# A change to a kernel

A Trainium2 kernel in raw Bass. Each change is traced through the code before it is run; then its result is given, and at the end why.

## The inputs

From the reference program:

~~~python
D_MODEL = 1024
BATCH = 1
SEQ = 256
DEPTH = 2
GRID_W = 64
CTX_LEN = 256
N_MIXERS = 2
N_RET_LAYERS = (DEPTH + 1) // 2
N_DIFF_LAYERS = DEPTH // 2
RET_HEADS = 4
RET_DK = D_MODEL // RET_HEADS
RET_DV = 2 * RET_DK
RET_CHUNK = 128
RET_IN = 2 * RET_HEADS * RET_DK + 3 * RET_HEADS * RET_DV
DIFF_HEADS = 8
DIFF_D = D_MODEL // (2 * DIFF_HEADS)
DIFF_Q_BLOCK = 128
FFN_HIDDEN = ((8 * D_MODEL // 3 + 127) // 128) * 128
CONV_W = 3
ROPE_BASE = 10000.0
EPS = 1e-6
DEPTH_2 = 1
HEAD_DIM = 64
N_HEADS_A = 8
N_HEADS_B = 8
D_A = N_HEADS_A * HEAD_DIM
D_B = N_HEADS_B * HEAD_DIM
N_IDX_HEADS = 8
IDX_DIM = 64
D_RNN = 512
N_RNN_BLOCKS = 8
RNN_BLOCK = D_RNN // N_RNN_BLOCKS
CONV_WIDTH = 4
LRU_C = 8.0
D_FF = 4 * D_MODEL
MOBA_BLOCK = 256
MOBA_TOPK = 3
DSA_MAX_TOPK = 256
Q_BLOCK = 128
N_BUCKETS = 32
MAX_DISTANCE = 128
N_BRANCHES = 3
N_ATTN_HEADS = N_HEADS_A + N_HEADS_B
NEG = -1e30
D_IN = sum(IN_SPLITS)
IN_OFFSETS = tuple(int(o) for o in np.cumsum(IN_SPLITS)[:-1])
def setup_inputs(seed=0):
    out = dict(first_inputs(seed))
    for name, value in second_inputs(seed + 1).items():
        if name != "x":
            out[name + "_2"] = value
    return out
def setup_inputs(seed=0):
    import zlib
    import numpy as np
    out = dict(_drawn_inputs(seed))
    spreads = {}
    factors = {'diff_lq1': 2.963,
     'diff_lk1': 4.29,
     'diff_lq2': 2.922,
     'diff_lk2': 3.953,
     'ffn_conv_b': 5.168,
     'b_r_2': 8.0,
     'b_i_2': 4.522}
    for name, (base, spread) in spreads.items():
        noise = np.random.default_rng([zlib.crc32(name.encode()), seed]).standard_normal(out[name].shape)
        drawn = base * np.exp(spread * noise) if base else spread * noise
        out[name] = __import__('jax').numpy.asarray(drawn.astype(out[name].dtype))
    for name, factor in factors.items():
        out[name] = (out[name] * factor).astype(out[name].dtype)
    return out
~~~

## The kernel

This version passes the check below. Parts that the changes do not touch are left out, as marked.

~~~python
import math
from contextlib import ExitStack
import numpy as np
import concourse.bass as bass
from concourse import mybir
ALU = mybir.AluOpType
ACT = mybir.ActivationFunctionType
AX = mybir.AxisListType
F32 = mybir.dt.float32
F32R = mybir.dt.float32r
BF16 = mybir.dt.bfloat16
P = 128
D = 1024
KD = D // P
SEQ, CTX = 256, 256
# ... lines 16 to 20 left out
FT = FH // P
DH, DD = 8, 64
# ... lines 23 to 28 left out
UNIT = 1024
# ... lines 30 to 104 left out
class Track:
    def __init__(self, eng):
        self.eng, self.n, self.i, self.per, self.start, self.last = eng, {}, None, {}, {}, None
# ... lines 108 to 110 left out
    def mark(self, ins, sem):
        ins.then_inc(sem, 1)
        self.n[sem.name] = self.n.get(sem.name, 0) + 1
        self.last = sem
    def settle(self):
        if self.last is not None:
            self.eng.wait_ge(self.last, self.value(self.last))
# ... lines 118 to 140 left out
def ds(i, n):
    return slice(i, i + n) if isinstance(i, int) else bass.ds(i, n)
def build(nc, a, out):
    ctx = ExitStack()
    with ctx:
        def sb(name, shape, dt=F32):
            return ctx.enter_context(nc.sbuf_tensor(name, shape, dt))
# ... lines 148 to 151 left out
        raw = sb("raw", [P, SLOTS, UNIT])
        wh = sb("wh", [P, SLOTS, UNIT], F32R)
        wl = sb("wl", [P, SLOTS, UNIT], F32R)
        uh = sb("uh", [P, KD, TOK], F32R)
        ul = sb("ul", [P, KD, TOK], F32R)
        ah = sb("ah", [P, SLOTS, TOK], F32R)
        al = sb("al", [P, SLOTS, TOK], F32R)
        c32 = sb("cvec", [P, KD, 32])
        picks = sb("pick", [P, 76])
        res = sb("res", [P, 4, D])
        junk = sb("junk", [P, D], BF16)
        ident = sb("ident", [P, P])
        kdif = sb("kdif", [P, 256])
        adas = sb("adas", [P, 2, 256])
        rows = sb("rows", [P, 5, P])
        gcol = sb("gcol", [P, 113])
        fcol = sb("fcol", [P, 104])
        fcol2 = sb("fcol2", [P, 88])
        mcol = sb("mcol", [P, 2, 2, 48])
        bcol = sb("bcol", [P, 96])
        acol = sb("acol", [P, 2, 8])
        st = sb("st", [P, 72])
        lgt = sb("lgt", [P, 5, 12])
        lamt = sb("lamt", [P, 8])
        lamq = sb("lamq", [P, 4, DD])
        epsc = sb("epsc", [P, 1])
        spare = sb("spare", [1, 1])
        ARENA = 79 * 256
        arena = sb("arena", [P, ARENA])
        ps = ctx.enter_context(nc.psum_tensor("ps", [P, 8, 512], F32))
# ... lines 182 to 210 left out
        aring = area(71, 2, UNIT)
# ... lines 212 to 222 left out
        ah8, al8 = (v[:, :, :].rearrange("p j (k n) -> p (j k) n", k=2) for v in (ah, al))
# ... lines 224 to 229 left out
        dpt = area(60, 2, 4, SEQ)
        dy = area(38, 2, 2, P)
# ... lines 232 to 271 left out
        def blocks_of(nt, half, mine):
            if nt == 4:
                return [(b, c, half * 4 + b, c) for b in (2 * mine, 2 * mine + 1) for c in range(2)]
            return [(mine, c, half * 4 + 2 * mine + c, 0) for c in range(2)]
# ... lines 276 to 281 stand in the diff
        hi_done = sem("hi_done")
        lo_done = sem("lo_done")
        ak_hi, ak_lo = sem("ak_hi"), sem("ak_lo")
        unit_used = sem("unit_used")
# ... lines 286 to 288 left out
        act_own = sem("act_own")
        vec_own = sem("vec_own")
# ... lines 291 to 334 left out
        dscored, dmax_ready = sem("dscored"), sem("dmax_ready")
        dexp_done, dprob_ready = sem("dexp_done"), sem("dprob_ready")
        dprob_turned, dpt_ready = sem("dprob_turned"), sem("dpt_ready")
        dvalued, drms_done, dy_ready = sem("dvalued"), sem("drms_done"), sem("dy_ready")
        dy_turned, dyt_hi, dyt_lo = sem("dy_turned"), sem("dyt_hi"), sem("dyt_lo")
# ... lines 340 to 462 left out
        def _(pe):
            S, G, A = Count(), Count(), Count()
# ... lines 465 to 470 left out
            def three(o, lh, ll, rh, rl, first, last):
# ... lines 472 to 539 left out
            def turn_rows(batch, n, loads):
                pe.wait_ge(rows_loaded[batch], 16 * loads)
                begin_row()
                pe.transpose(ps[:, main, 0:n], rows[0:n, batch, :], ident[0:n, 0:n]).then_inc(turned, 1)
# ... lines 544 to 645 left out
            def turn_gate(q, half):
                pe.wait_ge(ada_taken, 5 + q)
                pe.transpose(ps[0:16, half + 3, 256:256 + P], gate_cols, ident[:, :]).then_inc(gate_turned, 1)
# ... lines 649 to 692 left out
            for h in range(RH):
# ... lines 694 to 719 left out
                for j in dense_tokens(side):
# ... lines 721 to 724 left out
                    elif j == 1:
# ... lines 726 to 729 left out
                    elif j == 2:
# ... lines 731 to 736 left out
                for j in dense_tokens(main):
# ... lines 738 to 740 left out
                    elif j == 1:
# ... lines 742 to 744 left out
                for j in dense_tokens(side):
# ... lines 746 to 750 left out
                    elif j == 1:
# ... lines 752 to 770 left out
            last = G.now()
            G.next()
            for s, j in project_rows(main, 0):
                if (s, j) == (0, 0):
                    pe.wait_ge(emptied, last)
                    attend(pb, BWD_READS, (0, 1), side)
                elif (s, j) == (0, 2):
                    pe.wait_ge(gated, 4 * RH - 1)
                    attend(pb, BWD_READS, (2, 3), side)
                elif (s, j) == (1, 1):
                    pe.wait_ge(gated, 4 * RH)
                    turn_y(0, side)
                elif (s, j) == (1, 2):
# ... lines 784 to 812 left out
            for i in range(11):
# ... lines 814 to 822 left out
                elif i in (4, 6, 8):
                    pe.wait_ge(ada_taken, 10 + i // 2)
                elif i == 9:
                    mods_emptied(9)
                for j in dense_features(half):
# ... lines 828 to 831 left out
                    elif i in (3, 5, 7) and j == 2:
                        turn_mods(6 + i // 2, other)
                    elif i == 8 and j == 1:
# ... lines 835 to 852 left out
            def project_parts(x_half, c_half):
# ... lines 854 to 874 left out
                for tiles in ((0, 1), (2, 3)):
                    for j in range(SLOTS):
# ... lines 877 to 884 left out
                        elif j == SLOTS - 1:
# ... lines 886 to 892 left out
            heads_v = 4 - heads_q
            def turn_qk(i):
                pe.wait_ge(qk_rot, RH + i + 1)
                for h in range(2):
                    for t in range(2):
                        pe.transpose(ps[:, heads_q, h * SEQ + t * P:h * SEQ + (t + 1) * P], dqk[:, t, h * P:(h + 1) * P], ident[:, :])
                for h in range(2):
                    for t in range(4):
                        mm = pe.transpose(ps[:, heads_q + 1 + h, t * P:(t + 1) * P],
                                          dqk[:, t, 256 + h * P:256 + (h + 1) * P], ident[:, :])
                mm.then_inc(dqk_turned, 1)
            def score(i, h, t):
# ... lines 905 to 938 stand in the diff
            values_group = [0]
            def project_qk(i):
                g = G.next()
                if i:
                    pe.wait_ge(dqkt_ready, i)
                    if i > 1:
                        pe.wait_ge(dpt_ready, 2 * i - 2)
# ... lines 946 to 965 left out
            def project_v(i):
                g = G.next()
                if i:
                    pe.wait_ge(dexp_done, 4 * i)
                else:
                    pe.wait_ge(emptied, g - 1)
                for j in units():
                    for k in range(2):
                        f = 2 * j + k
                        for t in range(4):
                            mm = three(ps[:, heads_v + t, 0:256],
# ... lines 977 to 982 left out
            def attend_early(p, j):
                if j == 0:
                    if p:
                        values(p - 1)
                    score(p, 0, 0)
                elif j == 1:
                    score(p, 0, 1)
                    if p:
                        turn_dy(p - 1)
                elif j == 2:
                    score(p, 1, 0)
                    score(p, 1, 1)
            def project_heads():
                G.next()
                pe.wait_ge(dqkt_ready, DH // 2)
                pe.wait_ge(dpt_ready, DH - 2)
                for s in range(2):
# ... lines 1000 to 1012 stand in the diff
                                                   wh[:, j, c * 512:(c + 1) * 512], wl[:, j, c * 512:(c + 1) * 512], k == 0, k == KD - 1)
                                if 1 in z:
                                    mm.then_inc(unit_used, 1)
                                elif j == 3:
                                    mm.then_inc(rows_done, 1)
                                if not apart:
                                    yield k
            for i in range(DH // 2):
                for j in project_qk(i):
                    if i:
                        attend_early(i - 1, j)
                    elif j == 2:
                        pe.wait_ge(y_gated, 8)
                        turn_part(10, norm_b[1][2:4], heads_v)
                for j in project_v(i):
                    if j == 1:
                        turn_qk(i)
                    elif i and j == 2:
# ... lines 1031 to 1047 stand in the diff
                G.enter(i, 2)
                step_features(SEQ, fresh=True)
                step_features(SEQ)
            S.leave(5)
            G.leave(5)
# ... lines 1053 to 1075 left out
            def head_rows(h):
                return slice(64 * (h % 2), 64 * (h % 2) + 64), h // 2
            def turn_keys(half):
                for t in range(2):
                    mm = pe.transpose(ps[:, half, t * P:(t + 1) * P], ki2[:, t, :], ident[:, :])
# ... lines 1081 to 1088 left out
            def recurrent_gates(half):
                pe.wait_ge(mix_loaded, 64)
                pe.wait_ge(xcv_ready, 1)
                for z in range(2):
                    for b in range(8):
                        r, m = slice(64 * (b % 2), 64 * (b % 2) + 64), b // 2
# ... lines 1095 to 1106 left out
            def turn_probabilities(n, half):
                pe.wait_ge(prob_ready, n + 1)
                e = lg[:, n % 2, :]
                for x in range(4):
                    o = (x % 2) * SEQ
                    pe.transpose(ps[:, half + x // 2, o:o + P], e[:, 1024 + x * P:1024 + (x + 1) * P], ident[:, :])
                    pe.transpose(ps[:, half + x // 2, o + P:o + SEQ], e[:, x * SEQ:x * SEQ + P], ident[:, :])
                    mm = pe.transpose(ps[:, half + 2, x * P:(x + 1) * P], e[:, x * SEQ + P:(x + 1) * SEQ], ident[:, :])
# ... lines 1115 to 1143 left out
            for j, o in mix_step("f"):
# ... lines 1145 to 1147 left out
                elif j == 2:
# ... lines 1149 to 1156 left out
            for j, o in mix_step("f"):
# ... lines 1158 to 1160 left out
                elif j == 1:
                    pe.wait_ge(keys_ready, 1)
                    turn_probabilities(1, o)
                elif j == 2:
                    attend_values(1, o + 3)
            pe.wait_ge(yab_lo, 2)
            for j, o in mix_step("f"):
# ... lines 1168 to 1170 left out
                elif j == 2:
# ... lines 1172 to 1183 left out
            for j, o in mix_step("t"):
# ... lines 1185 to 1187 left out
                elif j == 2:
# ... lines 1189 to 1191 left out
            for j, o in mix_step("t"):
# ... lines 1193 to 1195 left out
                elif j == 2:
# ... lines 1197 to 1199 left out
            for j, o in mix_step("t"):
# ... lines 1201 to 1203 left out
                elif j == 1:
# ... lines 1205 to 1211 left out
            def rows_by_tile(half, lh8, ll8, kt, first, last, done):
                base = S.next() * SLOTS
                for t in range(2):
                    for j in range(SLOTS):
                        pe.wait_ge(lo_done, base + j + 1)
                        for c in range(2):
                            mm = three(ps[:, half + 2 * t + c, :], lh8[:, kt + j, t * P:(t + 1) * P], ll8[:, kt + j, t * P:(t + 1) * P],
                                       wh[:, j, c * 512:(c + 1) * 512], wl[:, j, c * 512:(c + 1) * 512],
                                       first and j == 0, last and j == SLOTS - 1)
                        if t:
                            mm.then_inc(unit_used, 1)
                        elif j == SLOTS - 1:
                            mm.then_inc(done, 1)
                        yield t, j
            def turn_merged(t, half):
                pe.wait_ge(merged, t + 1)
                for f in range(KD):
                    mm = pe.transpose(ps[:, half + 2 * t + f // 4, (f % 4) * P:(f % 4 + 1) * P],
                                      mg[:, 2 * t + f // 4, (f % 4) * P:(f % 4 + 1) * P], ident[:, :])
                mm.then_inc(mg_turned, 1)
            for kt in (0, 4):
                pe.wait_ge(yab_lo, 2 + kt // 2)
                hb = open_group()
                step_down(lambda t: hb + 2 * t, range(2), True, True, late=False, kt=kt, src=(ah8, al8))
# ... lines 1236 to 1246 left out
            for t, j in rows_by_tile(half, ctx_h, ctx_l, 0, True, False, wo_rows):
                if (t, j) == (0, 0):
                    turn_merged(1, 4 - half)
                elif (t, j) == (0, 3):
# ... lines 1251 to 1263 left out
        def _(act):
# ... lines 1265 to 1269 left out
            def split(size=UNIT, late=None, n=0, units=range(SLOTS)):
                s = W.next() if units[-1] == SLOTS - 1 else W.now()
                if late:
                    A.next()
                for j in units:
                    act.wait_ge(raw_loaded[j], s * 32 + 160)
                    if not (isinstance(s, int) and s == 0):
                        act.wait_ge(unit_used, s * SLOTS + (j - SLOTS + 1))
                    T.mark(act.activation(wh[:, j, 0:size], raw[:, j, 0:size], ACT.Copy), hi_done)
                    if late:
                        T.mark(act.activation(ah[:, j, 0:n], late(j), ACT.Copy), ak_hi)
# ... lines 1281 to 1295 left out
            def keep_ada(n, bank):
# ... lines 1297 to 1299 left out
                T.mark(act.activation(adas[:, n % 2, :], ps[:, bank, 0:256], ACT.Copy), ada_kept)
            def row_square(src, t, square, root, done):
                T.settle()
                T.mark(act.activation(junk[:, :], src, ACT.Square, scale=float(D) ** -0.5,
                                      accum_out=st[:, square + t:square + t + 1]), act_own)
                T.settle()
                T.mark(act.activation(st[:, root + t:root + t + 1], st[:, square + t:square + t + 1], ACT.Sqrt, bias=epsc[:, 0:1]), done)
            def apply_even(p, j, hb, x, k):
# ... lines 1308 to 1312 left out
                T.mark(act.activation(x[:, f, :], normed_out(hb, f), ACT.Identity, scale=acol[:, k, f:f + 1], bias=shift(k, f)), act_own)
                T.settle()
                act.wait_ge(part_odd, SLOTS * p + j + 1)
                T.mark(act.activation(uh[:, f:f + 2, k * SEQ:(k + 1) * SEQ], x[:, f:f + 2, :], ACT.Copy), part_hi)
            def split_rows(part, s, units):
                W.next() if units[-1] == SLOTS - 1 else None
                step = S_RETO + RH * part + s
                for j in units:
                    act.wait_ge(raw_loaded[j], step * 32 + 160)
                    act.wait_ge(unit_used, step * SLOTS + (j - SLOTS + 1))
# ... lines 1323 to 1328 stand in the diff
                        waits(t)
                    if T.last is not None:
                        T.settle()
                    T.mark(act.activation(junk[:, 0:width], src(t), ACT.Square, scale=float(width) ** -0.5,
                                          accum_out=st[:, cols[0] + t:cols[0] + t + 1]), act_own)
                T.settle()
                n = len(tiles)
                return act.activation(st[:, cols[1] + tiles[0]:cols[1] + tiles[0] + n],
                                      st[:, cols[0] + tiles[0]:cols[0] + tiles[0] + n], ACT.Sqrt, bias=epsc[:, 0:1])
            def norm_rows(nt, part):
# ... lines 1339 to 1342 left out
                for t in tiles:
                    if t % 2:
                        T.mark(act.activation(xn[:, t, :], res[:, t, :], ACT.Copy, scale=st[:, 8 + t:9 + t]), xn_act)
            rms_parts = [0]
            def prep(nt):
                norms[0] += 1
                act.wait_ge(acol_ready, norms[0])
                for half in range(2):
                    hb = group_full()
                    for b, c, f, k in blocks_of(nt, half, 0):
                        T.mark(act.activation(normed_block(nt, half, b, c), ps[:, hb + b, c * 256:(c + 1) * 256],
                                              ACT.Identity, scale=acol[:, k, f:f + 1], bias=shift(k, f)), act_own)
                    T.settle()
                    u, x = parts_of(uh, nt, half)
                    T.mark(act.activation(u[:, 0:2, :], x[:, 0:2, :], ACT.Copy), u_high)
                    halves[0] += 1
                    act.wait_ge(u_half, halves[0])
                    T.mark(act.activation(u[:, 2:4, :], x[:, 2:4, :], ACT.Copy), act_evac)
            def start_late(src, n, done):
# ... lines 1362 to 1365 left out
                for j in range(SLOTS):
                    T.mark(act.activation(ah[:, j, 0:n], src(j), ACT.Copy), ak_hi)
# ... lines 1368 to 1393 left out
            T.mark(act.activation(lgt[:, 2, :], lgt[:, 1, :], ACT.Exp, scale=-1.0), lg_exp)
            act.wait_ge(const_loaded, 16)
            act.wait_ge(lg_ready, 1)
            def take_qkt(n, half):
                act.wait_ge(qkt_turned, n + 1)
                T.mark(act.activation(qkt[:, 2 * (n % 2), :], ps[:, half, :], ACT.Copy), qkt_act)
            def take_y(n, half):
                act.wait_ge(y_turned, n + 1)
                h, o = n // 2, (n % 2) * SEQ
                T.mark(act.activation(yt[:, 4 * h:4 * h + 2, o:o + SEQ], ps[:, half, :].rearrange("p (f n) -> p f n", f=2), ACT.Copy), yt_act)
            def rms_attended(n, half):
                act.wait_ge(attended, n + 1)
                c = 16 + 6 * (n % 2)
                for t in range(2):
                    T.settle()
                    T.mark(act.activation(junk[:, 0:RDV], ps[:, half + t, :], ACT.Square, scale=float(RDV) ** -0.5,
                                          accum_out=st[:, c + t:c + t + 1]), act_own)
                T.settle()
                T.mark(act.activation(st[:, c + 2:c + 4], st[:, c:c + 2], ACT.Sqrt, bias=epsc[:, 0:1]), gate_rms)
            def keep_mods(q, half):
                act.wait_ge(ada_added, q + 1)
                act.wait_ge(ada_turned, 4 + q)
                T.mark(act.activation(adas[:, 0, :], ps[:, half + 3, 0:256], ACT.Copy), mods_kept)
            def keep_gate(q, half):
# ... lines 1418 to 1422 left out
                T.mark(act.activation(grow, ps[0:16, half + 3, 256:256 + P], ACT.Copy), gate_kept)
# ... lines 1424 to 1427 left out
            for h in range(RH):
# ... lines 1429 to 1440 left out
                T.mark(act.activation(qk[:, 2:4, :], ps[:, hb + 2:hb + 4, :], ACT.Copy), act_evac)
                split(units=range(3, 4))
                for z in range(2):
                    T.mark(act.activation(dec[:, z, :], kdist[:, z, :], ACT.Exp,
                                          scale=lgt[:, 4, h + 4 * z:h + 4 * z + 1]), (act_own, decay_exp)[z])
# ... lines 1446 to 1456 left out
                T.mark(act.activation(vres[:, 0:2, :], ps[:, hb:hb + 2, :], ACT.Copy), act_evac)
# ... lines 1458 to 1511 left out
            def project(source, n, after):
# ... lines 1513 to 1515 left out
                with act.Fori(0, 4) as i:
# ... lines 1517 to 1519 left out
                    split(UNIT, lambda j: source(i * 4 + (6 + j)), n)
# ... lines 1521 to 1545 left out
            def read_ffn(ft, n):
                p = par.base % 2
                hb = step_full()
                for m in range(2):
                    T.mark(act.activation(lin[:, p, m, 0:n], ps[:, hb + 2 + m, 0:n], ACT.Identity,
                                          scale=conv_col(n, ft + (FT + m)), bias=conv_col(n, ft + (3 * FT + m))),
                           (act_own, ffn_lin)[m])
# ... lines 1553 to 1555 left out
            for i in range(11):
# ... lines 1557 to 1565 left out
                elif i in (3, 5, 7):
# ... lines 1567 to 1569 left out
                elif i == 8:
# ... lines 1571 to 1573 left out
                elif i < 10:
                    split()
                else:
                    split(units=range(0, 3))
                    start_late(lambda j: hid[:, j, :], TOK, first + 2)
                    split(units=range(3, 4))
                read_ffn(2 * i, TOK)
# ... lines 1581 to 1586 stand in the diff
            split(units=range(0, 1))
            for n in (4, 5):
                square_h(n)
            split(units=range(1, 3))
# ... lines 1591 to 1604 left out
            T.mark(act.activation(lamt[:, 2:4], lamt[:, 0:2], ACT.Exp), lam_exp)
            heads_q = 4 * (par.base % 2)
            heads_v = 4 - heads_q
            def take_qk():
                step_full()
                T.mark(act.activation(dqk[:, 2:4, 256:512], ps[:, heads_q + 2:heads_q + 4, 256:512], ACT.Copy), act_evac)
            def take_v(i):
                step_full()
                T.mark(act.activation(dvs[i % 2][:, 0:2, :], ps[:, heads_v:heads_v + 2, 0:256], ACT.Copy), act_evac)
            def take_turned(i):
                act.wait_ge(dqk_turned, i + 1)
# ... lines 1616 to 1622 stand in the diff
                    T.mark(act.activation(dpr[:, h, 2 * c + t, :], ps[:, b + c, :], ACT.Exp, bias=st[:, 40 + o:41 + o],
                                          accum_out=st[:, 48 + o:49 + o]), (act_own, dexp_done)[c])
# ... lines 1625 to 1643 stand in the diff
                    rms_values(p - 1)
                split(size, units=range(0, 1))
                exponents(p, 0, 0)
                if p:
                    take_dy(p - 1)
                exponents(p, 0, 1)
                split(size, units=range(1, 2))
                exponents(p, 1, 0)
                exponents(p, 1, 1)
                split(size, units=range(2, 4))
            split(512)
            for i in range(DH // 2):
                if i:
                    attend_early(i - 1, 512)
                take_qk()
                split(units=range(0, 2))
                take_turned(i)
                split(units=range(2, 3))
                if i:
                    for h in range(2):
# ... lines 1664 to 1675 stand in the diff
            prep(2)
            first = par.now()
            with act.Fori(0, 5) as i:
                for c, n in ((W, 2), (S, 2), (par, 2), (F, 2)):
                    c.enter(i, n)
                T.enter(i, {hi_done: 8, act_evac: 2, act_own: 2, ffn_lin: 2})
# ... lines 1682 to 1686 left out
                c.leave(5)
            T.leave(5)
            split(units=range(0, 3))
            start_late(lambda j: hid2[:, j, :], SEQ, first + 2)
# ... lines 1691 to 1696 stand in the diff
            def read_half(dst):
                hb = step_full()
                T.mark(act.activation(dst[:, 0:2, :], ps[:, hb:hb + 2, 0:SEQ], ACT.Copy), act_evac)
            def read_values(dst):
                hb = step_full()
                T.mark(act.activation(dst, ps[:, hb, :], ACT.Copy), act_evac)
            def read_gate(c):
# ... lines 1704 to 1706 left out
                T.mark(act.activation(gates3[c // 2][:, :, c % 2, :], ps[:, hb:hb + 2, :], ACT.Tanh, scale=0.5), act_evac)
            def softmax(n, wide):
# ... lines 1709 to 1711 left out
                for x in range(4) if wide else range(4, 8):
                    c0, w = (x * SEQ, SEQ) if x < 4 else (1024 + (x - 4) * P, P)
                    T.mark(act.activation(e[:, c0:c0 + w], e[:, c0:c0 + w], ACT.Exp, bias=st[:, c + x:c + 1 + x],
                                          accum_out=st[:, c + 8 + x:c + 9 + x]), exp_done if x == 7 else act_own)
            def take_turned(n, half):
                act.wait_ge(prob_turned, n + 1)
                T.mark(act.activation(pts[:, 0:1024].rearrange("p (b n) -> p b n", b=2), ps[:, half:half + 2, :], ACT.Copy), pts_act)
            def take_values(n, bank):
                act.wait_ge(mix_valued, n + 1)
                T.mark(act.activation(ah8[:, 2 * n:2 * n + 2, :], ps[:, bank, :].rearrange("p (x n) -> p x n", x=2), ACT.Copy), yab_hi)
# ... lines 1722 to 1724 left out
            def take_recurrent(z, half):
                dst, b0 = ((rt, BR0), (it, BI0))[z]
                act.wait_ge(rnn_summed, 1)
                for m in range(4):
                    T.mark(act.activation(dst[:, m, :], ps[:, half + 2 * z + m // 2, (m % 2) * SEQ:(m % 2 + 1) * SEQ],
                                          ACT.Sigmoid, bias=gcol[:, b0 + m:b0 + m + 1]), rnn_taken if (z, m) == (1, 3) else act_own)
            def take_merged(t, half):
                act.wait_ge(mg_turned, t + 1)
                T.mark(act.activation(uh[:, :, SEQ + t * P:SEQ + (t + 1) * P],
                                      ps[:, half + 2 * t:half + 2 * t + 2, :].rearrange("p b (x n) -> p (b x) n", x=4), ACT.Copy, scale=0.5), mg_hi)
# ... lines 1735 to 1749 left out
            T.mark(act.activation(xcp, ps[:, hb:hb + 4, 0:SEQ], ACT.Copy), act_evac)
# ... lines 1751 to 1754 left out
            for m in range(4):
                T.mark(act.activation(xcv[:, m, :], xcp[:, m, :], ACT.Identity,
                                      scale=gcol[:, CW0 + 12 + m:CW0 + 13 + m], bias=gcol[:, CB0 + m:CB0 + m + 1]),
                       xc_lin if m == 3 else act_own)
# ... lines 1759 to 1768 left out
            for t in range(2):
                T.mark(act.activation(ki2[:, t, :].rearrange("p (z n) -> p z n", z=2),
                                      ps[:, hb + t, 0:64].unsqueeze(1).to_broadcast([P, 2, 64]), ACT.Copy), (act_own, act_evac)[t])
# ... lines 1772 to 1819 left out
            T.mark(act.activation(la, rt, ACT.Exp, scale=-1.0), act_own)
# ... lines 1821 to 1826 left out
            T.mark(act.activation(lt, lt, ACT.Sqrt), lru_root)
# ... lines 1828 to 1832 left out
            T.mark(act.activation(uh[:, 0:4, SEQ:TOK], gy, ACT.Copy), yc_hi)
# ... lines 1834 to 1839 left out
            take_merged(0, 4 - half)
            parts(2, 3)
            take_merged(1, 4 - half)
            par.base += 2
# ... lines 1844 to 1849 stand in the diff
                    split()
                wait_residual(part)
                norm_rows(2, part)
            prep(2)
# ... lines 1854 to 1872 left out
            with act.Fori(0, 7) as i:
# ... lines 1874 to 1876 left out
                split(UNIT, lambda j: hid3[:, i * 4 + (4 + j), :], SEQ)
# ... lines 1878 to 1886 left out
        def _(vec):
# ... lines 1888 to 1890 left out
            def split(size=UNIT, late=None, n=0, units=range(SLOTS)):
                s = W.next() if units[-1] == SLOTS - 1 else W.now()
                x = A.next() if late else None
                for j in units:
                    vec.wait_ge(hi_done, s * SLOTS + (j + 1))
                    T.mark(vec.tensor_tensor(wl[:, j, 0:size], raw[:, j, 0:size], wh[:, j, 0:size], ALU.subtract), lo_done)
                    if late:
                        vec.wait_ge(ak_hi, x * SLOTS + (j + 1))
                        T.mark(vec.tensor_tensor(al[:, j, 0:n], late(j), ah[:, j, 0:n], ALU.subtract), ak_lo)
# ... lines 1900 to 1932 left out
            def sum_unit(u):
# ... lines 1934 to 1938 left out
                for c in range(2):
                    o, w = sums[q][:, c, :], aring[:, u % 2, :]
                    if k:
                        ins = vec.scalar_tensor_tensor(out=o, in0=w, scalar=c32[:, k, c:c + 1], in1=o, op0=ALU.mult, op1=ALU.add)
# ... lines 1943 to 1955 left out
            def normalise_row(n, t, xn_t):
                vec.wait_ge(row_rms, n + 1)
                own(vec.reciprocal(st[:, 8 + t:9 + t], st[:, 4 + t:5 + t]))
                T.mark(vec.tensor_scalar(xn_t, res[:, t, :], st[:, 8 + t:9 + t], None, ALU.mult), xn_ready)
            def own(ins):
                T.mark(ins, vec_own)
                T.settle()
# ... lines 1963 to 1995 left out
            def norm_rows(nt, part, early=()):
# ... lines 1997 to 2001 left out
                T.mark(vec.reciprocal(st[:, 8 + tiles[0]:9 + tiles[-1]], st[:, 4 + tiles[0]:5 + tiles[-1]]), rstd_ready)
# ... lines 2003 to 2007 left out
            def prep(nt, gain0, scale0):
                for k in range(nt // 2):
                    if scale0 is None:
                        ins = vec.tensor_copy(acol[:, k, :], gcol[:, gain0:gain0 + 8])
                    else:
                        ins = vec.scalar_tensor_tensor(out=acol[:, k, :], in0=mcols(k, scale0, 8), scalar=1.0,
# ... lines 2014 to 2033 left out
            def log_sigmoid():
                vec.wait_ge(decay_loaded, 32)
                own(vec.tensor_copy(lgt[:, 0, 8:12], gcol[:, LAM0:LAM0 + 4]))
# ... lines 2037 to 2216 left out
            def project(source, n, nt, gate_dmas):
                T.settle()
                split(512, lambda j: source(4 + j // 2), n)
                with vec.Fori(0, 3) as i:
# ... lines 2221 to 2223 left out
                    split(UNIT, lambda j: source(i * 4 + (6 + j)), n)
# ... lines 2225 to 2228 left out
                split(UNIT, lambda j: source(18 + j), n)
# ... lines 2230 to 2238 left out
            def finish_rows(nt):
                halves = [4 * ((par.base + z) % 2) for z in range(nt // 2)]
                par.base += nt // 2
                for part in range(2):
# ... lines 2243 to 2245 left out
                    T.mark(vec.reciprocal(st[:, 8 + tiles[0]:9 + tiles[-1]], st[:, 4 + tiles[0]:5 + tiles[-1]]), vec_own)
# ... lines 2247 to 2276 left out
            def gate_row(n, half):
                vec.wait_ge(y_rms, n + 1)
                t = n % 4
                own(vec.reciprocal(st[:, 48 + t:49 + t], st[:, 44 + t:45 + t]))
# ... lines 2281 to 2304 left out
            for i in range(11):
# ... lines 2306 to 2313 left out
                elif i < 8:
# ... lines 2315 to 2330 left out
                elif i < 10:
# ... lines 2332 to 2357 left out
            for z in range(2):
                own(vec.tensor_tensor(lamq[:, z, :], lamq[:, z, :], lamq[:, 2 + z, :], ALU.mult))
                T.mark(vec.tensor_reduce(lamt[:, z:z + 1], lamq[:, z, :], AX.X, ALU.add), (vec_own, lam_dots)[z])
            vec.wait_ge(lam_exp, 1)
            own(vec.tensor_tensor(lamt[:, 4:5], lamt[:, 3:4], lamt[:, 2:3], ALU.subtract))
            own(vec.tensor_scalar(lamt[:, 4:5], lamt[:, 4:5], -LAM_INIT, None, ALU.add))
            own(vec.tensor_scalar(lamt[:, 5:6], gcol[:, SUB0:SUB0 + 1], 1.0 - LAM_INIT, None, ALU.mult))
            heads_q = 4 * (par.base % 2)
            heads_v = 4 - heads_q
# ... lines 2367 to 2381 left out
                tick(qk_rot)
                tick(emptied)
            def take_v(i):
                step_full()
# ... lines 2386 to 2392 stand in the diff
            def combine(i, h, t):
                o = 4 * h + 2 * t
                vec.wait_ge(dexp_done, 4 * i + 2 * h + t + 1)
                T.settle()
                own(vec.reciprocal(st[:, 56 + o:58 + o], st[:, 48 + o:50 + o]))
                own(vec.scalar_tensor_tensor(out=st[:, 64 + o // 2:65 + o // 2], in0=st[:, 48 + o:49 + o], scalar=lamt[:, 4:5],
# ... lines 2399 to 2417 stand in the diff
                split(size, units=range(0, 1))
                if p:
                    scale_values(p - 1)
                combine(p, 0, 0)
                row_maxima(p, 0, 1)
                if p:
                    take_dy(p - 1)
                combine(p, 0, 1)
                split(size, units=range(1, 2))
                row_maxima(p, 1, 0)
                row_maxima(p, 1, 1)
                combine(p, 1, 0)
                combine(p, 1, 1)
                split(size, units=range(2, 4))
            split(512)
            for i in range(DH // 2):
                if i:
                    attend_early(i - 1, 512)
# ... lines 2436 to 2445 stand in the diff
            prep(2, 48, 32)
            with vec.Fori(0, 5) as i:
                for c, n in ((W, 2), (S, 2), (par, 2), (F, 2), (E, 2)):
                    c.enter(i, n)
# ... lines 2450 to 2481 left out
            def choose(rounds, last=False):
                T.settle()
                pick(rounds)
                if last:
# ... lines 2486 to 2513 left out
            def normalise(n):
# ... lines 2515 to 2517 left out
                own(vec.reciprocal(st[:, c + 8:c + 16], st[:, c + 8:c + 16]))
# ... lines 2519 to 2523 left out
            def take_values(n, bank):
                vec.wait_ge(yab_hi, n + 1)
                T.mark(vec.tensor_tensor(al8[:, 2 * n:2 * n + 2, :], ps[:, bank, :].rearrange("p (x n) -> p x n", x=2),
                                         ah8[:, 2 * n:2 * n + 2, :], ALU.subtract), yab_lo)
            def weigh(t, n, v):
                vec.wait_ge(idx_taken, 2 - t)
                own(vec.tensor_scalar(wk[:, t, 0:n], v[:, 0, :], wiw[:, t, 0:1], None, ALU.mult))
                for i in range(1, 8):
                    h = (i % 4) * 2 + i // 4
                    own(vec.scalar_tensor_tensor(out=wk[:, t, 0:n], in0=v[:, i, :], scalar=wiw[:, t, h:h + 1],
# ... lines 2534 to 2536 left out
                own(vec.scalar_tensor_tensor(out=wk[:, t, 0:n], in0=wk[:, t, 0:n], scalar=float(8 * HD) ** -0.5,
# ... lines 2538 to 2765 left out
        def _(pool):
# ... lines 2767 to 2777 left out
            pool.dma_start(ident[:, :], a["k_ident"]).then_inc(ident_loaded, 16)
# ... lines 2779 to 2781 left out
            pool.memset(epsc[:, :], EPS).then_inc(eps_set, 1)
# ... lines 2783 to 2872 left out
~~~

## The check

Each version is built for the chip and then run in the instruction-level simulator with its race detector on. The run must end, and the outputs must be finite and agree with the reference within bounds. A version can fail by a data race, a semaphore race, a deadlock, NaN or inf, wrong values, a read of memory that it has not written, or a refusal by the build. The simulator fills memory that was never written with NaN and refuses most reads of bytes that still belong to an earlier tile.

## Change 1, to the kernel above

~~~diff
--- before.py
+++ after.py
@@ -276,6 +276,11 @@
         def normed_block(nt, half, b, c):
             x = parts_of(uh, nt, half)[1]
             return x[:, b, c * 256:(c + 1) * 256] if nt == 4 else x[:, 2 * b + c, :]
+        def score_bank(i, h, t):
+            return 0 if (h, t) == ((1, 1) if i == LAST else (1, 0)) else 2
+        LAST = DH // 2 - 1
+        def value_bank(i, h):
+            return 2 + h if i == LAST else h
         def tiles_of(nt, part):
             return range(part * nt // 2, (part + 1) * nt // 2)
         raw_loaded = [sem(f"raw_loaded{j}") for j in range(SLOTS)]
@@ -905,34 +910,37 @@
                 if (h, t) == (0, 0):
                     pe.wait_ge(dqkt_ready, i + 1)
                     pe.wait_ge(emptied, values_group[0])
-                elif (h, t) != (1, 0):
-                    pe.wait_ge(dexp_done, 4 * i + h + t)
-                elif i:
-                    pe.wait_ge(dyt_lo, i)
-                b = heads_v if (h, t) == (1, 0) else heads_v + 2
+                elif score_bank(i, h, t) == 0:
+                    if i:
+                        pe.wait_ge(dyt_lo, i)
+                else:
+                    pe.wait_ge(dexp_done, 4 * i + (2 if (h, t) == (1, 0) else h + t))
+                b = heads_v + score_bank(i, h, t)
                 for c in range(2):
                     r = slice(64 * c, 64 * c + 64)
                     mm = pe.matmul(ps[:, b + c, :], dqt[r, h, t * P:(t + 1) * P], dkt[r, h, :], start=True, stop=True)
                 mm.then_inc(dscored, 1)
             def turn_dprob(i, h, b):
                 pe.wait_ge(dprob_ready, 4 * i + 2 * h + 2)
+                if i == LAST:
+                    pe.wait_ge(dexp_done, 4 * i + 3 + h)
                 for k in range(4):
                     for t in range(2):
                         c = (k % 2) * SEQ + t * P
                         mm = pe.transpose(ps[:, b + k // 2, c:c + P], dpr[:, h, t, k * P:(k + 1) * P], ident[:, :])
                 mm.then_inc(dprob_turned, 1)
-            def values(i):
-                pe.wait_ge(dpt_ready, 2 * i + 2)
+            def values(i, heads=range(2)):
+                pe.wait_ge(dpt_ready, 2 * i + heads[-1] + 1)
                 pe.wait_ge(emptied, values_group[0])
-                for h in range(2):
+                for h in heads:
                     for t in range(2):
                         for k in range(4):
-                            mm = pe.matmul(ps[:, heads_v + h, t * P:(t + 1) * P], dpt[:, h, k, t * P:(t + 1) * P],
+                            mm = pe.matmul(ps[:, heads_v + value_bank(i, h), t * P:(t + 1) * P], dpt[:, h, k, t * P:(t + 1) * P],
                                            dvs[i % 2][:, k, h * P:(h + 1) * P], start=k == 0, stop=k == 3)
                     mm.then_inc(dvalued, 1)
-            def turn_dy(i):
-                pe.wait_ge(dy_ready, 2 * i + 2)
-                for h in range(2):
+            def turn_dy(i, heads=range(2)):
+                pe.wait_ge(dy_ready, 2 * i + heads[-1] + 1)
+                for h in heads:
                     for t in range(2):
                         mm = pe.transpose(ps[:, heads_v, h * SEQ + t * P:h * SEQ + (t + 1) * P], dy[:, h, t, :], ident[:, :])
                 mm.then_inc(dy_turned, 1)
@@ -1000,13 +1008,11 @@
                     base = S.next() * SLOTS
                     for half in (range(0, 2), range(2, 4)):
                         apart = s == 1 and half[0] == 2
-                        if apart:
-                            turn_dy(DH // 2 - 1)
                         for z in ((0,), (1,)) if apart else ((0, 1),):
                             for j in half:
                                 pe.wait_ge(lo_done, base + j + 1)
                                 k = 4 * s + j
-                                pe.wait_ge(dyt_lo, k // 2 + 1)
+                                pe.wait_ge(dyt_lo, LAST + 1 + k % 2 if apart else k // 2 + 1)
                                 for t in z:
                                     for c in range(2):
                                         mm = three(ps[:, heads_q + 2 * t + c, :], ah8[:, k, t * P:(t + 1) * P], al8[:, k, t * P:(t + 1) * P],
@@ -1031,17 +1037,24 @@
                         pe.wait_ge(dqkt_ready, i + 1)
                         for h in range(2):
                             turn_dprob(i - 1, h, heads_q + 2 * h)
-            last = DH // 2 - 1
+            score(LAST, 0, 0)
+            values(LAST - 1)
+            score(LAST, 0, 1)
             for k in project_heads():
-                if k < 4:
-                    attend_early(last, k)
+                if k == 1:
+                    turn_dy(LAST - 1)
+                    score(LAST, 1, 0)
+                    score(LAST, 1, 1)
+                elif k == 2:
+                    turn_dprob(LAST, 0, heads_v + 2)
+                elif k == 3:
+                    turn_dprob(LAST, 1, heads_v)
+                    values(LAST, range(0, 1))
                 elif k == 4:
-                    pe.wait_ge(dexp_done, 4 * last + 3)
-                    turn_dprob(last, 0, heads_v)
-                else:
-                    pe.wait_ge(dexp_done, 4 * last + 4)
-                    turn_dprob(last, 1, heads_v + 2)
-                    values(last)
+                    values(LAST, range(1, 2))
+                    turn_dy(LAST, range(0, 1))
+                elif k == 5:
+                    turn_dy(LAST, range(1, 2))
             turn_normed(2)
             with pe.Fori(0, 5) as i:
                 S.enter(i, 2)
@@ -1323,6 +1336,9 @@
                     T.mark(act.activation(wh[:, j, :], raw[:, j, :], ACT.Copy), hi_done)
                     o = part * SEQ
                     T.mark(act.activation(ah[:, j, o:o + SEQ], yt[:, 4 * s + j, o:o + SEQ], ACT.Copy), ak_hi)
+            def roots_next():
+                T.settle()
+                T.mark(act.activation(st[:, 71:72], epsc[:, 0:1], ACT.Sqrt), act_own)
             def rms(tiles, src, width, cols, waits=None):
                 for t in tiles:
                     if waits:
@@ -1581,6 +1597,7 @@
             project(lambda k: hid[:, k, :], TOK, par.now())
             shift0[0] = 0
             layer[0] = 1
+            roots_next()
             act.wait_ge(rows_done, 1)
             for t in range(2):
                 square_y(t, side)
@@ -1616,7 +1633,7 @@
                 T.mark(act.activation(dqt, ps[:, heads_q, :].rearrange("p (h n) -> p h n", h=2), ACT.Copy, scale=DD ** -0.5), act_own)
                 T.mark(act.activation(dkt, ps[:, heads_q + 1:heads_q + 3, :], ACT.Copy), dqkt_ready)
             def exponents(i, h, t):
-                b = heads_v if (h, t) == (1, 0) else heads_v + 2
+                b = heads_v + score_bank(i, h, t)
                 act.wait_ge(dmax_ready, 4 * i + 2 * h + t + 1)
                 for c in range(2):
                     o = 4 * h + 2 * t + c
@@ -1625,19 +1642,29 @@
             def take_dprob(i, h, b):
                 act.wait_ge(dprob_turned, 2 * i + h + 1)
                 T.mark(act.activation(dpt[:, h, :, :], ps[:, b:b + 2, :].rearrange("p b (k n) -> p (b k) n", k=2), ACT.Copy), dpt_ready)
-            def rms_values(i):
-                for h in range(2):
+            def square_values(i, heads=range(2)):
+                for h in heads:
                     act.wait_ge(dvalued, 2 * i + h + 1)
                     for t in range(2):
                         o = 2 * h + t
                         T.settle()
-                        T.mark(act.activation(junk[:, 0:P], ps[:, heads_v + h, t * P:(t + 1) * P], ACT.Square,
+                        T.mark(act.activation(junk[:, 0:P], ps[:, heads_v + value_bank(i, h), t * P:(t + 1) * P], ACT.Square,
                                               scale=st[:, 56 + 2 * o:57 + 2 * o], accum_out=st[:, 16 + o:17 + o]), act_own)
-                T.settle()
-                T.mark(act.activation(st[:, 20:24], st[:, 16:20], ACT.Sqrt, scale=1.0 / P, bias=epsc[:, 0:1]), drms_done)
-            def take_dy(i):
-                act.wait_ge(dy_turned, i + 1)
-                T.mark(act.activation(ah8[:, 2 * i:2 * i + 2, :], ps[:, heads_v, :].rearrange("p (h n) -> p h n", h=2), ACT.Copy,
+            def root_values(heads=range(2)):
+                T.settle()
+                c = slice(2 * heads[0], 2 * heads[-1] + 2)
+                T.mark(act.activation(st[:, 20:24][:, c], st[:, 16:20][:, c], ACT.Sqrt, scale=1.0 / P, bias=epsc[:, 0:1]), drms_done)
+            def exponents_next():
+                T.settle()
+                T.mark(act.activation(st[:, 70:71], epsc[:, 0:1], ACT.Exp), act_own)
+            def rms_values(i):
+                square_values(i)
+                root_values()
+            def take_dy(i, heads=range(2)):
+                act.wait_ge(dy_turned, i + heads[-1] + 1 if i == LAST else i + 1)
+                k, o = 2 * i + heads[0], heads[0] * SEQ
+                n = len(heads)
+                T.mark(act.activation(ah8[:, k:k + n, :], ps[:, heads_v, o:o + n * SEQ].rearrange("p (h n) -> p h n", h=n), ACT.Copy,
                                       scale=lamt[:, 5:6]), dyt_hi)
             def attend_early(p, size):
                 if p:
@@ -1664,12 +1691,26 @@
                         take_dprob(i - 1, h, heads_q + 2 * h)
                 split(units=range(3, 4))
                 take_v(i)
-            last = DH // 2 - 1
-            attend_early(last, UNIT)
+            exponents(LAST, 0, 0)
+            square_values(LAST - 1)
+            exponents(LAST, 0, 1)
+            root_values()
+            exponents_next()
+            split(units=range(0, 1))
+            take_dy(LAST - 1)
+            exponents(LAST, 1, 0)
+            exponents(LAST, 1, 1)
+            roots_next()
+            split(units=range(1, 2))
+            take_dprob(LAST, 0, heads_v + 2)
+            split(units=range(2, 3))
+            take_dprob(LAST, 1, heads_v)
+            split(units=range(3, 4))
             for h in range(2):
-                take_dprob(last, h, heads_v + 2 * h)
-            rms_values(last)
-            take_dy(last)
+                square_values(LAST, range(h, h + 1))
+                root_values(range(h, h + 1))
+            for h in range(2):
+                take_dy(LAST, range(h, h + 1))
             S.base += 2
             finish_rows(2)
             shift0[0] = 24
@@ -1691,6 +1732,7 @@
             split(units=range(3, 4))
             read_ffn(20, SEQ)
             project(lambda k: hid2[:, k, :], SEQ, par.now())
+            roots_next()
             finish_rows(2)
             shift0[0] = None
             prep(2)
@@ -1844,6 +1886,7 @@
             split()
             S.base += 2
             par.next()
+            roots_next()
             for part in range(2):
                 rows_full(part)
                 if part:
@@ -2386,7 +2429,7 @@
                 T.mark(vec.tensor_copy(dvs[i % 2][:, 2:4, :], ps[:, heads_v + 2:heads_v + 4, 0:256]), vec_own)
                 close()
             def row_maxima(i, h, t):
-                b, o = heads_v if (h, t) == (1, 0) else heads_v + 2, 40 + 4 * h + 2 * t
+                b, o = heads_v + score_bank(i, h, t), 40 + 4 * h + 2 * t
                 vec.wait_ge(dscored, 4 * i + 2 * h + t + 1)
                 T.settle()
                 T.mark(vec.tensor_reduce(st[:, o:o + 2], ps[:, b:b + 2, :], AX.X, ALU.max, negate=True), dmax_ready)
@@ -2399,19 +2442,23 @@
                                              in1=st[:, 57 + o:58 + o], op0=ALU.mult, op1=ALU.mult))
                 T.mark(vec.scalar_tensor_tensor(out=dpr[:, h, t, :], in0=dpr[:, h, 2 + t, :], scalar=st[:, 64 + o // 2:65 + o // 2],
                                                 in1=dpr[:, h, t, :], op0=ALU.mult, op1=ALU.add), dprob_ready)
-            def scale_values(i):
-                vec.wait_ge(drms_done, i + 1)
-                T.settle()
-                own(vec.reciprocal(st[:, 24:28], st[:, 20:24]))
-                for h in range(2):
+            def scale_values(i, heads=range(2)):
+                vec.wait_ge(drms_done, i + heads[-1] + 1 if i == LAST else i + 1)
+                T.settle()
+                c = slice(2 * heads[0], 2 * heads[-1] + 2)
+                own(vec.reciprocal(st[:, 24:28][:, c], st[:, 20:24][:, c]))
+                for h in heads:
                     for t in range(2):
                         o = 2 * h + t
-                        T.mark(vec.tensor_scalar(dy[:, h, t, :], ps[:, heads_v + h, t * P:(t + 1) * P], st[:, 56 + 2 * o:57 + 2 * o],
+                        T.mark(vec.tensor_scalar(dy[:, h, t, :], ps[:, heads_v + value_bank(i, h), t * P:(t + 1) * P],
+                                                 st[:, 56 + 2 * o:57 + 2 * o],
                                                  st[:, 24 + o:25 + o], ALU.mult, ALU.mult), (vec_own, dy_ready)[t])
-            def take_dy(i):
-                vec.wait_ge(dyt_hi, i + 1)
-                T.mark(vec.scalar_tensor_tensor(out=al8[:, 2 * i:2 * i + 2, :], in0=ps[:, heads_v, :].rearrange("p (h n) -> p h n", h=2),
-                                                scalar=lamt[:, 5:6], in1=ah8[:, 2 * i:2 * i + 2, :],
+            def take_dy(i, heads=range(2)):
+                vec.wait_ge(dyt_hi, i + heads[-1] + 1 if i == LAST else i + 1)
+                k, o = 2 * i + heads[0], heads[0] * SEQ
+                n = len(heads)
+                T.mark(vec.scalar_tensor_tensor(out=al8[:, k:k + n, :], in0=ps[:, heads_v, o:o + n * SEQ].rearrange("p (h n) -> p h n", h=n),
+                                                scalar=lamt[:, 5:6], in1=ah8[:, k:k + n, :],
                                                 op0=ALU.mult, op1=ALU.subtract), dyt_lo)
             def attend_early(p, size):
                 row_maxima(p, 0, 0)
@@ -2436,10 +2483,22 @@
                 take_qk()
                 split()
                 take_v(i)
-            last = DH // 2 - 1
-            attend_early(last, UNIT)
-            scale_values(last)
-            take_dy(last)
+            row_maxima(LAST, 0, 0)
+            combine(LAST, 0, 0)
+            row_maxima(LAST, 0, 1)
+            combine(LAST, 0, 1)
+            scale_values(LAST - 1)
+            split(units=range(0, 1))
+            take_dy(LAST - 1)
+            row_maxima(LAST, 1, 0)
+            row_maxima(LAST, 1, 1)
+            combine(LAST, 1, 0)
+            combine(LAST, 1, 1)
+            split(units=range(1, 4))
+            for h in range(2):
+                scale_values(LAST, range(h, h + 1))
+            for h in range(2):
+                take_dy(LAST, range(h, h + 1))
             S.base += 2
             take_gates(2, 2)
             finish_rows(2)
~~~

### Trace

1. The hunks, in order.
 - `score_bank`, `LAST` = 3 and `value_bank` are added. At i=3, scores (0,0), (0,1), (1,0) use banks heads_v+2,3 and (1,1) uses +0,1; values use bank +2+h.
 - PE `score`, `turn_dprob`, `values` and `turn_dy` get new waits on `dyt_lo`, `dexp_done`, `dpt_ready`, `dy_ready`, and a `heads` argument.
 - `project_heads` drops its inner `turn_dy` and waits per head on `dyt_lo`.
 - The PE tail is rewritten over k=0..5.
 - ACT gains `roots_next` (writes st[71]) and `exponents_next` (writes st[70]).
 - ACT `rms_values` is divided into `square_values` and `root_values`; `take_dy` works per head.
 - The ACT tail is rewritten.
 - VectorE `row_maxima`, `scale_values` and `take_dy` follow the same bank and head rules.
 - The VectorE tail is rewritten; its `combine` calls move relative to `scale_values`.

2. Definitions. `st` has 72 columns, so 70 and 71 are in bounds. The printed uses are 40-47 (maxima), 48-55 (exp sums), 56-63 (reciprocals) and 64-67 (lambda ratios). The ratio columns stop at 64+6//2 = 67, so the new scratch columns miss them. `epsc` is an SBUF column already used as a bias. `LAST` is defined before any call of `score_bank`.

3. PE score waits, i=3. (0,0): `dqkt_ready` 4 and `emptied`. (0,1): `dexp_done` 12+1 = 13, so exponents of (0,0) have left banks +2,3. (1,0): `dexp_done` 14, so (0,1) has left them. (1,1): `dyt_lo` 3, the VectorE `take_dy(2)`, which itself waits for ACT's `dyt_hi`; banks +0,1 are free by then. For i<3, (1,0) waits `dyt_lo` i, (0,1) waits 4i+1 and (1,1) waits 4i+2, the old numbers. These close.

4. Probability transposes. Head 0 goes into +2,3 after `dprob_ready` 14 and `dexp_done` 15, so (1,0) is consumed. Head 1 goes into +0,1 after 16 and 16. `values(3,(0,))` waits `dpt_ready` 7, then writes bank +2; head 1 waits 8, then writes +3. ACT's copy of head 0 out of +2,3 is finished at 7. This closes.

5. Counts in the final projection. `dyt_lo` gives 1, 2, 3 for i=0..2, then 4 and 5 per head. k=6 waits 3+1+0 = 4 and k=7 waits 5. `drms_done` gives 3, then 4 and 5; VectorE waits 3+0+1 = 4 and 5. `dy_turned` likewise gives 4 and 5. No cycle appears: PE issues turns of head 0 at k=4 and head 1 at k=5, both before k=6 needs them.

6. Bank heads_v at the end. `turn_dy(LAST, range(1, 2))` waits only `dy_ready` 8 and writes columns 256:512. VectorE reaches `take_dy(LAST, range(0, 1))`, a read of columns 0:256 of the same bank, after giving `dy_ready` 8. Does anything hold the PE write behind that read? PE at k=5 waits on `dyt_lo` 3 and `lo_done`, neither of which covers it. The Trainium skill's PSUM page says that two engines on one bank and quadrant collide even at disjoint columns. The order is unproved; about a dozen matmuls of unit k=5 stand between the two turns, so the overlap is possible rather than certain.

7. Reciprocal columns of `st`. `combine(i,h,t)` writes `st[:, 56 + o:58 + o]` with o = 4h+2t: (0,0) writes 56-57, (0,1) writes 58-59. Readers from the pair before: ACT `square_values(2)` with `scale=st[:, 56 + 2 * o:57 + 2 * o]`, o = 2h+t, so 56, 58, 60, 62; and VectorE `scale_values(2)` with the same four columns. In `attend_early`, `scale_values(p - 1)` stands before `combine(p, 0, 0)`, and it waits `drms_done`, which ACT gives after all its squares. The new VectorE tail reads `row_maxima(LAST, 0, 0)`, `combine(LAST, 0, 0)`, `row_maxima(LAST, 0, 1)`, `combine(LAST, 0, 1)`, `scale_values(LAST - 1)`. Is the overwrite of 56 ordered with ACT's read?

8. The orders by hand. ACT: `exponents(3,0,0)` ends with `dexp_done` 13. Then `square_values(2)` waits `dvalued` 5, settles, and reads st[56] for head 0, t=0. VectorE: `combine(3,0,0)` waits `dexp_done` 12+0+0+1 = 13, settles its own work, and writes st[56:58]. Both start from the same event. ACT's next increment is after its read and VectorE does not wait on it; ACT waits for PE's `dvalued` and its own marks, neither of which depends on the combine. PE gives `dvalued` from `values(2)`, waiting on `dpt_ready` 6 and `emptied`. No path exists in either direction. This is a read and a write of the same SBUF bytes without order.

9. Column 58 in the same stretch. ACT squares with the old st[58] before `exponents(3,0,1)` gives `dexp_done` 14, which `combine(3,0,1)` awaits, so that access is ordered. Yet `scale_values(2)` later multiplies pair 2's head 0, t=1 by the new st[58], while its root came from the old one. The scale no longer cancels in the normalisation, so pair 2's head 0 rows are finite but wrong on every schedule. Columns 60 and 62 are safe, since `combine(3,1,*)` follows `scale_values(2)`.

10. Remaining places. `dpr`: pair 2's head 0 was transposed with `dprob_turned` before `take_dprob(2,0)`, ahead of `exponents(3,0,0)` on ACT. `dy` for LAST is rewritten after `take_dy(2)` on VectorE, which depends on `dy_turned` 3. `roots_next` and `exponents_next` settle first and write columns with no reader whose index is printed in full.

11. Weighing. The unordered pair on st[56] holds on every schedule and sits earliest in the tail; the race detector should report it while running. The wrong scale of step 9 is also certain but would appear only at the output comparison, and the shared bank of step 6 comes later. The forecast is a data race on `st` between ACT's square and VectorE's reciprocal.

Verdict before the run: it fails with a data race (chance of passing: 4 in 100).

### Result

The version failed with a data race.

~~~text
RaceCondition: Single-core race (core 0)
READ(st) without proper synchronization with prior op WRITE(st) which is DVE instruction #921, but this READ is only synchronized with DVE instructions through #920.
Prior Instruction I-13699 : DVE Reciprocal wait:S[dmax_ready]>=13 out=[dt.float32@st_set+56:[[72, 128], [1, 2]]] in=[dt.float32@st_set+48:[[72, 128], [1, 2]]]  update:S[vec_own]++1
Current Instruction I-10763 : ACT Activation wait:S[dexp_done]>=13 out=[dt.bfloat16@junk_set:[[1024, 128], [1, 128]], dt.float32@st_set+16:[[72, 128], [1, 1]]] in=[dt.float32@ps_set:[[4096, 128], [1, 128]], 0, dt.float32@st_set+56:[[72, 128], [1, 1]], 0] func=ActivationFunctionType.Square  update:S[act_own]++1
~~~

## Trying a fix

Steps 7 to 9 found it: DVE's `combine(LAST, 0, 0)` reciprocal writes `st` 56:58 while ACT's `square_values(LAST - 1)` reads column 56. `scale_values(LAST - 1)` must precede both head 0 combines. Step 6's shared bank also needs a wait on `dyt_lo` 4.

~~~diff
--- before.py
+++ after.py
@@ -941,4 +941,6 @@
             def turn_dy(i, heads=range(2)):
                 pe.wait_ge(dy_ready, 2 * i + heads[-1] + 1)
+                if heads[0]:
+                    pe.wait_ge(dyt_lo, LAST + 1)
                 for h in heads:
                     for t in range(2):
@@ -2485,8 +2487,8 @@
                 take_v(i)
             row_maxima(LAST, 0, 0)
+            row_maxima(LAST, 0, 1)
+            scale_values(LAST - 1)
             combine(LAST, 0, 0)
-            row_maxima(LAST, 0, 1)
             combine(LAST, 0, 1)
-            scale_values(LAST - 1)
             split(units=range(0, 1))
             take_dy(LAST - 1)
~~~

`scale_values(2)` waits for `drms_done` 3, which follows all of ACT's squares, so both readers finish before the columns change. `row_maxima(LAST, 0, 1)` stays ahead, because `root_values` follows the exponents that await it. The new PE wait needs only the turn of head 0 issued at k=4, so no cycle appears. The remaining risk is a hidden fault in left-out waits, in the bank shared with the next group or in the added scratch columns. Chance of passing: 82 in 100.

The patched version passed the check.

The run agrees with the new order. Pair 2 is read out before its columns change, which cures the fault; it gives up only the combines of pair 3's head 0 ahead of that scaling. The patched version was not run on a chip. By the code the wait on `dyt_lo` puts head 1's turn behind both engines' reads of head 0; it was not tested alone, so no run shows that it was needed. "needs only the turn of head 0" is too narrow: VectorE scales head 1 first, which also needs `values(LAST, range(1, 2))`, issued at k=4.

## Why change 1 failed

The rule is in the code and the message: two engines touch one address, at least one of them writing, with no semaphore path. The Trainium skill's overview calls unsynchronised concurrent access a real hazard. Before the change, `attend_early` put `scale_values(p - 1)` ahead of the combines, and its wait for ACT's root protected these columns. A chip would be harmed: even with the read first, `scale_values(2)` takes column 58 after pair 3 has overwritten it. The size of that error was not run.

The trace in hindsight. The forecast was right, and steps 7 and 8 decided it.

False: step 9, "pair 2's head 0 rows are finite but wrong on every schedule". Only its t=1 rows are certain. For t=0 the square may also read the new column 56, as in the reported order, and the scale then cancels except for `EPS`.

False: step 1, where `score` and `turn_dprob` are said to get a `heads` argument; of the four PE functions it names, only `values` and `turn_dy` do.

False: step 2, "The printed uses are 40-47"; columns 4 to 11 and 16 to 27 are also printed. Columns 70 and 71 still miss every use whose index is printed in full; `softmax` and `normalise` index `st` from a base `c` whose value is left out.

Step 6's dozen matmuls rest on the left-out body of `three`. Its shared-bank doubt was not reached by the failing run; the patched version closes it with a wait for `dyt_lo` 4 before head 1's turn. No run shows whether the check would have reported it.

To carry over. When a software pipeline is reordered so that the next pair's statistics are computed before the last pair is scaled, list the columns both pairs share and check that every old read, on each engine, is ordered before the new write.
